# Two-layer modulated transformer with two attention branches and sixteen routed experts

A Trainium2 kernel in Tile, and a series of changes to it. Each change is traced through the code, then its result is given.

Each of the two layers projects the normalised input, runs two attention branches, merges them with sigmoid gates, applies an output projection and layer norm, and then routes tokens to sixteen experts. Large products go through `gemm3`, which takes both operands already split into an fp32r high part and a low part and accumulates three matmuls per contraction step in PSUM. Before the router is used, a fold scales `wrt` by the modulation columns and subtracts its mean, so that the router logits can be taken from `x1`, with the row's `st[1]` and the vector `rrow` applied later. SBUF and PSUM tiles come from tagged pools whose slots rotate, and Tile orders the accesses of a tile from its access history, except the `y2` stores that `tc.declare_no_dep` exempts from each other; `tc.issue_after` adds pure issue-order edges. Experts split their weights as they go, and an `If` block handles tokens beyond an expert's capacity.

## The inputs

The reference program's inputs, by name, type and shape:

~~~text
x: float32 [1, 512, 1024]
c: float32 [1, 1024]
w_ada: float32 [2, 1024, 6144]
b_ada: float32 [2, 6144]
w_in: float32 [2, 1024, 5120]
q_norm_g: float32 [2, 64]
k_norm_g: float32 [2, 64]
w_branch_a: float32 [2, 512, 1024]
w_branch_b: float32 [2, 256, 1024]
w_out: float32 [2, 1024, 1024]
ln1_g: float32 [2, 1024]
ln1_b: float32 [2, 1024]
w_router: float32 [1024, 16]
router_bias: float32 [16]
w_exp_gate: float32 [2, 16, 1024, 256]
w_exp_up: float32 [2, 16, 1024, 256]
w_exp_down: float32 [2, 16, 256, 1024]
ln2_g: float32 [2, 1024]
ln2_b: float32 [2, 1024]
~~~

## The kernel

This version passes the check below. Parts that the changes do not touch are left out, as marked.

~~~python
from contextlib import ExitStack
import numpy as np
import concourse.bass as bass
import concourse.tile as tile
from concourse import mybir
F32 = mybir.dt.float32
F32R = mybir.dt.float32r
BF16 = mybir.dt.bfloat16
I32 = mybir.dt.int32
AF = mybir.ActivationFunctionType
OP = mybir.AluOpType
X = mybir.AxisListType.X
PSUM = bass.MemoryType.PSUM
DRAM = bass.MemoryType.DRAM
P = 128
S = 512
D = 1024
NT = S // P
DEPTH = 2
HD = 64
NE = 16
NG = 4
CAP = 128
LIM = CAP
ALPHA = float((2.0 * DEPTH) ** 0.25)
LN_EPS = 1e-5
RMS_EPS = 1e-6
FAR = 1.0e6
NEG = -1.0e30
_COLS = {}
def constants():
    parts = []
    off = [0]
    def add(name, a):
        a = np.asarray(a, np.float32).reshape(P, -1)
        _COLS[name] = (off[0], a.shape[1])
        off[0] += a.shape[1]
        parts.append(a)
# ... lines 39 to 42 left out
    col = np.tile(np.arange(64), S // 64).astype(np.float32)
# ... lines 44 to 51 left out
    def bias(g, dist, valid):
        b = -slope[4 * g:4 * g + 4, None, None] * dist[None].astype(np.float32)
        b = np.where(valid[None], b, np.float32(NEG))
        return b[[0, 2, 1, 3]].transpose(1, 0, 2)
# ... lines 56 to 61 left out
    add("tp1", np.tile(np.arange(1, NT + 1), (P, 1)))
    add("iota", np.tile(p, (P, 1)))
    add("low", np.tile(np.tril(np.ones((4, 4)), -1).reshape(1, 16), (P, 1)))
# ... lines 65 to 70 left out
def build(tc, A, out, dbg=None):
    nc = tc.nc
    dbg = dbg or {}
    with ExitStack() as es:
        pool = lambda **k: es.enter_context(tc.tile_pool(**k))
# ... lines 76 to 84 left out
        V, ACT, PE, PO, SY = nc.vector, nc.scalar, nc.tensor, nc.gpsimd, nc.sync
        def f4(name, shape, dt=F32):
            return fp.tile([P] + list(shape), dt, tag="f4", name=name)
        def e8(name, shape, dt=F32):
            return ep.tile([P] + list(shape), dt, tag="e8", name=name)
        def sc(name, shape, dt=F32, p=P):
            return sp.tile([p] + list(shape), dt, tag="sc", name=name)
        def small(name, shape, dt=F32, bufs=4, p=P):
            return sm.tile([p] + list(shape), dt, tag=name, name=name, bufs=bufs)
        def pmm(shape, name="mm"):
            return ps.tile(shape, F32, tag="mm", name=name, bufs=2)
        def ptp(shape, name="tp", dt=F32):
            return ps.tile(shape, dt, tag="tp", name=name, bufs=2)
        def pat(shape, name="at"):
            return ps.tile(shape, F32, tag="at", name=name, bufs=4)
        def tcols(t):
            return slice(t * P, (t + 1) * P)
        def dump(name, ap, view):
            if name in dbg:
                SY.dma_start(view(dbg[name]), ap)
        cond = cst.tile([P, 8], F32, name="cond")
# ... lines 106 to 116 left out
        for n in ("ident", "tokp", "tp1", "low", "mhalf"):
            o, w = _COLS[n]
            t = cst.tile([P, w], F32, name="c_" + n)
# ... lines 120 to 122 left out
        one = cst.tile([P, 1], F32, name="one")
        V.memset(one, 1.0)
        identr = cst.tile([P, P], F32R, name="identr")
        V.tensor_copy(identr, ident)
        trib = cst.tile([P, P], BF16, name="trib")
        PO.dma_start(trib, csrc[:, _COLS["tri"][0]:_COLS["tri"][0] + P])
        oneb = cst.tile([P, P], BF16, name="oneb")
        V.memset(oneb, 1.0)
        low = ct["low"].rearrange("p (i j) -> p i j", i=4)[:, None]
        selr = cst.tile([P, 2, P], F32R, name="selr")
        mhalf = ct["mhalf"]
        selc = sc("selc", [2, P])
        ACT.dma_start(selc, csrc[:, _COLS["sel"][0]:_COLS["sel"][0] + 2 * P].rearrange("p (a b) -> p a b", a=2))
        V.tensor_copy(selr, selc)
        iotab = cst.tile([P, P], BF16, name="iotab")
        PO.dma_start(iotab, csrc[:, _COLS["iota"][0]:_COLS["iota"][0] + P])
        brows = sc("brows", [P])
        ACT.dma_start(brows[0:96, :], A["b_ada"].rearrange("l (c n) -> (l c) n", n=P))
        bcol = cst.tile([P, 96], F32, name="bcol")
        pb = ptp([P, 96])
        PE.transpose(pb, brows[0:96, :], ident[0:96, 0:96])
        V.tensor_copy(bcol, pb)
        wrt = cst.tile([P, 8, NE], F32, name="wrt")
        rbias = cst.tile([P, NE], F32, name="rbias")
        ACT.dma_start(rbias, A["router_bias"][None, :].to_broadcast([P, NE]))
        y2 = dr.tile([2 * S, D], F32, name="y2")
        mcol = {(l, k): cst.tile([P, 8], F32, name=f"mc{l}_{k}") for l in range(DEPTH) for k in range(6)}
        moddr = {(l, k): dr.tile([1, D], F32, name=f"mod{l}_{k}") for l in range(DEPTH) for k in range(2, 6)}
        xdr = dr.tile([S, D], F32, name="xdr")
        def wraw(src, shape, tag="raw"):
            if tag in ("f4", "row"):
                n = 1024 // shape[1]
                raws = [(fp if tag == "f4" else rp).tile([P, n] + shape[1:], F32, tag=tag, name="raw4") for _ in range(shape[0] // n)]
                for i, raw in enumerate(raws):
                    SY.dma_start(raw, src[:, i * n:(i + 1) * n])
                return lambda s: raws[s.start // n][:, s.start % n:s.start % n + s.stop - s.start]
            raw = wp.tile([P] + shape, F32, tag="raw", name="raw", bufs=NRAW) if tag == "raw" else e8("raw8", shape)
            SY.dma_start(raw, src)
            return lambda s: raw[:, s]
        def wsplit(src, shape, big=False, tag="raw", behind=(), pool=()):
            raw = src if callable(src) else wraw(src, shape, tag)
            a = shape[0]
            h = 512 // shape[1] if shape[1] < 512 else 1
            hs = []
            if big:
                h = a // 2
                Hb = e8("wHb", shape, F32R)
                Lb = e8("wLb", shape, F32R)
            for i in range(a // h):
                s = slice(i * h, (i + 1) * h)
                if big:
                    H, L = Hb[:, s], Lb[:, s]
                else:
                    H = wp.tile([P, h] + shape[1:], F32R, tag="wH", name="wH", bufs=NWH)
                    L = wp.tile([P, h] + shape[1:], F32R, tag="wL", name="wL", bufs=NWH)
                with ExitStack() as order:
                    for z in behind:
                        order.enter_context(tc.issue_after(z.ins))
                    ACT.copy(H, raw(s))
                    (PO if i in pool else V).tensor_tensor(L, raw(s), H.bitcast(F32), op=OP.subtract)
                hs.append((H, L))
            return lambda k, c: tuple(z[:, k % h, c] for z in hs[k // h])
        def gemm3(o, ks, lf, rf):
            n = len(ks)
            for i, k in enumerate(ks):
                lH, lL = lf(k)
                rH, rL = rf(k)
                PE.matmul(o, lhsT=lH, rhs=rH, start=(i == 0), stop=False)
                PE.matmul(o, lhsT=lH, rhs=rL, start=False, stop=False)
                PE.matmul(o, lhsT=lL, rhs=rH, start=False, stop=(i == n - 1))
        def row_load(src):
            r = rp.tile([P, D], F32, tag="row", name="row")
            ACT.dma_start(r, src.to_broadcast([P, D]))
            return r
        def ada_raw(l, c, h, m, tag="raw"):
            if tag == "e8":
                raw = e8("eraw", [m, 512])
            else:
                raw = wp.tile([P, m, 512], F32, tag="raw", name="araw", bufs=NRAW)
            SY.dma_start(raw, A["w_ada"][l, h * m * P:(h + 1) * m * P, c * 512:(c + 1) * 512]
                         .rearrange("(k p) n -> p k n", p=P))
            return raw
        def ada_mac(acc, raw, k0, m, first, skip=0):
            for k in range(skip, m):
                ck = cond[:, k0 + k:k0 + k + 1]
                if first and k == skip:
                    last = V.tensor_scalar(acc, raw[:, k, :], ck, None, op0=OP.mult)
                else:
                    last = V.scalar_tensor_tensor(acc, raw[:, k, :], ck, acc, op0=OP.mult, op1=OP.add)
            return last
        def ada_acc(l, c):
            acc = sp.tile([P, 512], F32, tag="acc", name="acc", bufs=2)
            for h in range(2):
                ada_mac(acc, ada_raw(l, c, h, 4), 4 * h, 4, h == 0)
            return acc
        def ada_cols(lhs, rhs, n):
            p = pat([P, 4], "adap")
            for i in range(8):
                o = 64 * (i % 2)
                for k in range(n):
                    PE.matmul(p[o:o + 64, i // 2:i // 2 + 1], lhsT=lhs(k)[:, i * 64:(i + 1) * 64], rhs=rhs(k),
                              start=(k == 0), stop=(k == n - 1))
            return p
        def ada_col(l, c, acc, part=None):
# ... lines 227 to 233 left out
            if c % 2 == 1 and kind >= 2:
# ... lines 235 to 238 left out
                PO.dma_start(moddr[l, kind].rearrange("o (k n) -> (o k) n", n=P), r[0:8, :])
        def pool_rsqrt(name, src, eps, mult, n):
            r = small(name, [n])
            PO.tensor_scalar(r, src, mult, eps, op0=OP.mult, op1=OP.add)
            PO.tensor_tensor(r, r, mhalf[:, :n], op=OP.pow)
            return r
        def parts(src, lo, hi):
            if not isinstance(src, list):
                return [(src[:, lo:hi], slice(lo, hi))]
            r = []
            for i in range(2):
                a, b = max(lo, 512 * i), min(hi, 512 * i + 512)
                if a < b:
                    r.append((src[i][:, a - 512 * i:b - 512 * i], slice(a, b)))
            return r
        def stats(src):
            st = small("st", [2, 6])
            for i in range(2):
                V.bn_stats(st[:, i, :], parts(src, i * 512, (i + 1) * 512)[0][0])
            mv = small("mv", [2])
            V.bn_aggr(mv, st.rearrange("p a b -> p (a b)"))
            r = pool_rsqrt("rstd", mv[:, 1:2], LN_EPS, 1.0, 1)
            nb = small("nb", [1])
            PO.tensor_scalar(nb, mv[:, 0:1], r, -1.0, op0=OP.mult, op1=OP.mult)
            return mv[:, 0:1], r, nb
        issued = {}
        def norm(src, name, g, b, st=None, cut=None):
            cut = cut or CUT
            m, r, nb = st or stats(src)
            n = f4(name, [D])
            for p, z in parts(src, cut, D):
                issued["act"] = ACT.activation(n[:, z], p, AF.Identity, bias=nb, scale=r)
            for p, z in parts(src, 0, cut):
                V.scalar_tensor_tensor(n[:, z], p, m, g[:, z], op0=OP.subtract, op1=OP.mult)
            a, z = slice(0, cut), slice(cut, D)
            issued["dve"] = V.scalar_tensor_tensor(n[:, a], n[:, a], r, b[:, a], op0=OP.mult, op1=OP.add)
            if cut < D:
                PO.tensor_tensor(n[:, z], n[:, z], g[:, z], op=OP.mult)
                PO.tensor_tensor(n[:, z], n[:, z], b[:, z], op=OP.add)
            return n
        def plain(src, dst, st=None):
            m, r, nb = st or stats(src)
            ACT.activation(dst, src, AF.Identity, bias=nb, scale=r)
        def transposes(src, dst, n, w=P):
            for i in range(n):
                PE.transpose(dst[:, i, :], src(i), ident)
        def split_ps(p, H, L):
            ACT.copy(H, p)
            return V.tensor_sub(L, p, H.bitcast(F32))
        def w_block(l, c):
            return wsplit(A["w_in"][l][:, c:c + 256].rearrange("(k p) n -> p k n", p=P), [8, 256])
        def head_first(xt):
# ... lines 291 to 300 left out
            for c in (2, 3, 0, 1):
                raw = ada_raw(0, c, 0, 4, tags.pop(0))
                part = ada_cols(lambda k: raw[:, k], lambda k: cond[:, k:k + 1], NPE)
                acc = sp.tile([P, 512], F32, tag="acc", name="acc", bufs=2)
# ... lines 305 to 312 left out
            def apply(k):
                z, H, L = (u[k // 2][:, k % 2, :] for u in (zT, hH, hL))
                i = V.tensor_scalar(z, z, mcol[0, 1][:, k:k + 1], mcol[0, 0][:, k:k + 1], op0=OP.mult, op1=OP.add)
                ACT.copy(H, z)
                (PO if k % 2 else V).tensor_tensor(L, z, H.bitcast(F32), op=OP.subtract)
                return i
            W = w_block(0, 0)
# ... lines 320 to 326 left out
        def head_next(l):
            hH = [f4(f"hH{i}", [2, S], F32R) for i in range(4)]
            hL = [f4(f"hL{i}", [2, S], F32R) for i in range(4)]
            def tile_in(t, x, st):
                z = f4("hn", [D])
                plain(x, z, st)
                F = f4("hF", [8, P])
# ... lines 334 to 345 left out
        def layer(l, hH, hL, W0, after=None):
            def hcol(k, s):
                return hH[k // 2][:, k % 2, s], hL[k // 2][:, k % 2, s]
            def wblk(c):
                return w_block(l, c)
# ... lines 351 to 374 left out
            for b in range(3):
                W = wblk(256 * b) if b else W0
# ... lines 377 to 386 left out
            def ada_step():
                acc = ada_acc(l + todo[0] // 12, todo[0] % 12) if todo else None
                if done:
                    c, prev = done.pop()
                    ada_col(l + c // 12, c % 12, prev)
                if todo:
                    done.append((todo.pop(0), acc))
            qB, kB, vB = [], [], []
            def perm(ap, g, b):
                if g == 0:
                    return ap[..., tcols(b)]
                return ap.rearrange("p (t c) -> p c t", c=4)[:, b, :]
            def fill_b():
                for g in range(3):
                    qkb = e8("qkB", [4, S])
                    for which, lst in ((0, qB), (1, kB)):
                        W = wblk(768 + 768 * which + 256 * g)
# ... lines 404 to 412 left out
                    W = wblk(2304 + 256 * g)
# ... lines 414 to 431 left out
            def fill_g():
                for j in range(4):
                    dst = e8("gate", [4, S])
                    for b in range(2):
                        W = wblk(3072 + 512 * j + 256 * b)
                        for c in range(2):
                            p = pmm([P, S])
                            gemm3(p, range(8), lambda k: W(k, slice(c * P, (c + 1) * P)), lambda k: hcol(k, slice(0, S)))
                            ACT.copy(dst[:, 2 * b + c, :], p)
                            yield
                        ada_step()
                    gates.append(dst)
            fillb, fillg = fill_b(), fill_g()
            def step(f, n=1):
                for _ in range(n):
                    next(f, None)
# ... lines 448 to 452 left out
            QK = {}
# ... lines 454 to 479 left out
            def qk_trans(t):
                q2, k2 = QK.pop(t)
                for u in range(2):
                    p = ptp([P, 4, P], dt=F32R)
                    for i in range(4):
                        PE.transpose(p[:, i, :], q2[:, 4 * u + i].rearrange("p a d -> p (a d)"), identr)
                    ACT.copy(qT[u][:, :, tcols(t)], p.bitcast(F32))
                p = ptp([P, 4, P], dt=F32R)
                for i in range(4):
                    PE.transpose(p[:, i, :], k2[:, i // 2, i % 2].rearrange("p a d -> p (a d)"), identr)
                ACT.copy(kTH[:, :, tcols(t)], p[:, 0:2, :].bitcast(F32))
                V.tensor_copy(kTL[:, :, tcols(t)], p[:, 2:4, :].bitcast(F32))
# ... lines 492 to 503 left out
            PR, AV = {}, {}
# ... lines 505 to 518 left out
            def a_trans(h, t):
                if t == 0:
                    AV[h] = [rp.tile([P, 2, S], F32, tag="row", name=f"pT{i}") for i in range(2)]
                pT = AV[h]
                pp = PR.pop((h, t))
                p = ptp([P, 4, P])
                transposes(lambda i: pp[:, i * P:(i + 1) * P], p, 4)
                ACT.copy(pT[0][:, :, tcols(t)], p[:, 0:2, :])
                V.tensor_copy(pT[1][:, :, tcols(t)], p[:, 2:4, :])
            def a_out(h):
                kv = h // 4
                pT = AV.pop(h)
                o = 64 * (h % 2)
                if h % 2 == 0:
                    AV["p"] = pat([P, S], "av")
                av = AV["p"]
                for kt in range(NT):
                    PE.matmul(av[o:o + 64, :], lhsT=vA[:, kt, kv * HD:(kv + 1) * HD], rhs=pT[kt // 2][:, kt % 2, :],
                              start=(kt == 0), stop=(kt == NT - 1))
                if h % 2 == 1:
                    ACT.copy(aT[h // 4][:, (h // 2) % 2, :], av)
            units = [(h, t) for h in range(8) for t in range(NT)]
            LAG = 2
# ... lines 542 to 555 left out
            for g, w in ((0, 1024), (1, 1024)):
                o = _COLS[f"bias{g}"][0]
                bt = rp.tile([P, w], F32, tag="row", name="biasB")
# ... lines 559 to 564 left out
            PB, OB = {}, {}
            def b_segs(g, b):
                if g:
                    return [(b, 0, P)]
                lo = max(0, P * b - 64)
                r = []
                for z in (b, b + 1):
                    a0, a1 = max(0, P * z - 64), min(S, P * z + 64)
                    r.append((z, a0 - lo, a1 - a0))
                return r
# ... lines 575 to 627 left out
            LAG = 2
# ... lines 629 to 635 left out
            rows = [rp.tile([P, 2, S], F32, tag="row", name=f"st{i}")[0:4] for i in range(2)]
            nat = sc("nat", [2, 3, NT, 4])
            for q, src in enumerate((nmB, dB)):
                V.tensor_copy(nat[:, q, 0], src[:, 0])
                for g in (1, 2):
# ... lines 641 to 643 left out
                    r = rows[q][:, g - 1, :]
                    ACT.copy(r, p[0:4, :])
                    p = ptp([P, NT, 4])
                    for t in range(NT):
                        PE.transpose(p[:, t, :], r[:, tcols(t)], ident[0:4, 0:4])
                    V.tensor_copy(nat[:, q, g], p)
            nm, dn = nat[:, 0], nat[:, 1]
            all3 = lambda z: z[:, None].to_broadcast([P, 3, NT, 4])
            zt = small("zt", [NT, 4], bufs=1)
            V.tensor_tensor(zt, nm[:, 0], nm[:, 1], op=OP.min)
            V.tensor_tensor(zt, zt, nm[:, 2], op=OP.min)
            V.tensor_tensor(nm, all3(zt), nm, op=OP.subtract)
            last = ACT.activation(nm, nm, AF.Exp)
            V.tensor_mul(dn, dn, nm)
            V.tensor_add(zt, dn[:, 0], dn[:, 1])
            V.tensor_add(zt, zt, dn[:, 2])
            V.reciprocal(zt, zt)
            whl = sc("whl", [3, NT, 2, 4], F32)
            V.tensor_mul(nm, nm, all3(zt))
            hi = sc("whi", [3, NT, 4], F32R)
            V.tensor_copy(hi, nm)
            V.tensor_copy(whl[:, :, :, 0], hi.bitcast(F32))
            V.tensor_sub(whl[:, :, :, 1], nm, hi.bitcast(F32))
            wrow = [rp.tile([P, 2, S], F32R, tag="row", name=f"wr{i}")[0:8] for i in range(2)]
            wrow = [wrow[0][:, 0, :], wrow[0][:, 1, :], wrow[1][:, 0, :]]
            for g in range(3):
                p = ptp([P, S])
                for t in range(NT):
                    PE.transpose(p[0:8, tcols(t)], whl[:, g, t].rearrange("p a b -> p (a b)"), ident)
                ACT.copy(wrow[g], p[0:8, :])
            aH = [f4(f"aH{i}", [2, S], F32R) for i in range(2)]
            aL = [f4(f"aL{i}", [2, S], F32R) for i in range(2)]
            for i in range(2):
                ACT.copy(aH[i], aT[i])
                V.tensor_sub(aL[i], aT[i], aH[i].bitcast(F32))
            ACT.dma_start(wrt, A["w_router"].rearrange("(k p) e -> p k e", p=P))
            ones = sc("ones", [P])
            V.memset(ones, 1.0)
            wsh = sc("wsh", [8, NE])
            col = lambda k: mcol[l, k][:, :, None].to_broadcast([P, 8, NE])
            V.tensor_mul(wsh, wrt, col(3))
            V.tensor_mul(wrt, wrt, col(4))
            wk = sc("wk", [2, NE])
            for i, w in enumerate((wrt, wsh)):
                V.reduce_sum(wk[:, i], w.rearrange("p k e -> p e k"), axis=X)
            pr = ptp([P, 2, NE])
            PE.matmul(pr, lhsT=ones, rhs=wk, start=True, stop=True)
            rrow = small("rrow", [NE], bufs=1)
            V.tensor_copy(rrow, pr[:, 1])
            V.scalar_tensor_tensor(wrt, pr[:, 0:1].to_broadcast([P, 8, NE]), -1.0 / D, wrt, op0=OP.mult, op1=OP.add)
            step(fillg, 100)
            for j in (0, 2, 1, 3):
                for b in range(2):
                    with tc.issue_after(last.ins):
                        ACT.activation(gates[j][:, 2 * b:2 * b + 2], gates[j][:, 2 * b:2 * b + 2], AF.Sigmoid)
            wa = A["w_branch_a"][l]
# ... lines 700 to 702 left out
            def join():
                for i in range(2):
                    for g in range(3):
                        p = pat([P, S], "fb")
                        PE.matmul(p, lhsT=selr[0:8, i, :], rhs=wrow[g], start=True, stop=True)
                        V.tensor_mul(oB[g][:, i, :], oB[g][:, i, :], p)
                    PO.tensor_tensor(oB[0][:, i, :], oB[0][:, i, :], oB[1][:, i, :], op=OP.add)
                    V.tensor_add(oB[0][:, i, :], oB[0][:, i, :], oB[2][:, i, :])
                    dump(f"bT{l}", oB[0][:, i, :], lambda a: a[i * P:(i + 1) * P])
                    ACT.copy(bH[:, i, :], oB[0][:, i, :])
                    V.tensor_sub(bL[:, i, :], oB[0][:, i, :], bH[:, i, :].bitcast(F32))
            for b in range(2):
                if b == 1:
                    join()
                WA = wsplit(wa[:, 512 * b:512 * b + 512].rearrange("(k p) n -> p k n", p=P), [4, 512])
                for c in range(4):
                    p = (pat if c in PAPAT else pmm)([P, S], "pa")
                    gemm3(p, range(4), lambda k: WA(k, slice(c * P, (c + 1) * P)),
                          lambda k: (aH[k // 2][:, k % 2, :], aL[k // 2][:, k % 2, :]))
                    V.tensor_mul(gates[b][:, c, :], p, gates[b][:, c, :])
            mH = [f4(f"mH{i}", [2, S], F32R) for i in range(4)]
            mL = [f4(f"mL{i}", [2, S], F32R) for i in range(4)]
            for b in range(2):
                WB = wsplit(wb[:, 512 * b:512 * b + 512].rearrange("(k p) n -> p k n", p=P), [2, 512])
                for c in range(4):
                    ch = 4 * b + c
                    p = (pat if c in PBPAT else pmm)([P, S], "pb")
                    gemm3(p, range(2), lambda k: WB(k, slice(c * P, (c + 1) * P)), lambda k: (bH[:, k, :], bL[:, k, :]))
                    ga, gb = gates[b][:, c, :], gates[2 + b][:, c, :]
                    V.tensor_mul(gb, p, gb)
                    (PO if c in PBPO else V).tensor_tensor(ga, ga, gb, op=OP.add)
                    dump(f"mT{l}", ga, lambda a: a[ch * P:(ch + 1) * P])
                    Hm, Lm = mH[ch // 2][:, ch % 2, :], mL[ch // 2][:, ch % 2, :]
                    ACT.copy(Hm, ga)
                    V.tensor_sub(Lm, ga, Hm.bitcast(F32))
            r_g1 = row_load(moddr[l, 2])
            r_g = row_load(A["ln1_g"][l:l + 1, :])
            r_b = row_load(A["ln1_b"][l:l + 1, :])
            xr = []
            for t in range(NT):
                z = f4(f"xr{t}", [D])
                ACT.dma_start(z, (A["x"][0] if l == 0 else xdr)[tcols(t), :])
                ACT.mul(z, z, ALPHA)
                xr.append(z)
            WO = [wsplit(A["w_out"][l][:, 256 * b:256 * b + 256].rearrange("(k p) n -> p k n", p=P), [8, 256], big=(b >= 2), pool=WOPO[b])
                  for b in range(4)]
            r_sc2 = row_load(moddr[l, 4])
            r_sh2 = row_load(moddr[l, 3])
            lg = pat([P, NT, NE], "lg")
            rt = lambda n, shape: small("rt_" + n, shape, bufs=1)
            sco = rt("sco", [NT, NE])
            h2d = dr.tile([S, D], F32, name=f"h2d{l}")
            x1 = []
            def out_block(t, b):
                cb = slice(256 * b, 256 * b + 256)
                p = (pat if b in OPAT else pmm)([P, 256], "mo")
                gemm3(p, range(8), lambda k: (mH[k // 2][:, k % 2, tcols(t)], mL[k // 2][:, k % 2, tcols(t)]),
                      lambda k: WO[b](k, slice(0, 256)))
                y = sc("mix", [256])
                V.tensor_mul(y, p, r_g1[:, cb])
                PO.tensor_tensor(xr[t][:, cb], xr[t][:, cb], y, op=OP.add)
            def tile_x1(t):
                for b in range(1, 4):
                    out_block(t, b)
                n = norm(xr[t], "x1", r_g, r_b)
                dump(f"x1_{l}", n, lambda a: a[tcols(t)])
                x1.append(n)
                hT = f4("x1T", [8, P])
                for q in range(2):
                    p = ptp([P, 4, P])
                    transposes(lambda i: n[:, (4 * q + i) * P:(4 * q + i + 1) * P], p, 4)
                    ACT.copy(hT[:, 4 * q:4 * q + 4, :], p)
                for k in range(8):
                    PE.matmul(lg[:, t, :], lhsT=hT[:, k, :], rhs=wrt[:, k, :], start=(k == 0), stop=(k == 7))
            def tile_h2(t):
                n = x1[t]
                st = stats(n)
                V.scalar_tensor_tensor(sco[:, t], lg[:, t], st[1], rrow, op0=OP.mult, op1=OP.add)
                n2 = norm(n, "h2", r_sc2, r_sh2, st, CUTH)
                dump(f"h2_{l}", n2, lambda a: a[tcols(t)])
                SY.dma_start(h2d[tcols(t), :], n2)
                ACT.mul(n, n, ALPHA)
            for t in range(NT):
                out_block(t, 0)
            for t in range(NT + HLAG):
                if t < NT:
                    tile_x1(t)
                if t >= HLAG:
                    tile_h2(t - HLAG)
            PRE = {}
            def x_src(e, w):
                if (e, w) in PRE:
                    return PRE.pop((e, w))
                return A["w_exp_" + w][l, e].rearrange("(k p) n -> p k n", p=P)
            x_shape = lambda w: [2, D] if w == "down" else [8, 256]
            for e, w, tag in AHEADW:
                PRE[e, w] = wraw(x_src(e, w), x_shape(w), tag)
            ACT.activation(sco, sco, AF.Sigmoid)
            sel = rt("sel", [NT, NE])
            V.tensor_add(sel, sco, rbias[:, None, :].to_broadcast([P, NT, NE]))
            NTG = NT * NG
            g4 = lambda z: z.rearrange("p t (g e) -> p (t g) e", g=NG)
            cmp = sc("cmp", [2, NTG, 4, 4])
            def ranks(v, n, dst):
                d, e = cmp[:, 0, 0:n], cmp[:, 1, 0:n]
                V.tensor_tensor(d, v[:, :, None, :].to_broadcast([P, n, 4, 4]), v[:, :, :, None].to_broadcast([P, n, 4, 4]),
                                op=OP.subtract)
                V.scalar_tensor_tensor(e, d, 0.0, low.to_broadcast([P, n, 4, 4]), op0=OP.is_equal, op1=OP.mult)
                V.scalar_tensor_tensor(d, d, 0.0, e, op0=OP.is_gt, op1=OP.add)
                V.reduce_sum(dst, d, axis=X)
            rank = rt("rank", [NTG, 4])
            ranks(g4(sel), NTG, rank)
            top = rt("top", [NTG, 4])
            V.scalar_tensor_tensor(top, rank, 2.0, g4(sel), op0=OP.is_lt, op1=OP.mult)
            gs = rt("gs", [NT, NG])
            V.reduce_sum(gs.rearrange("p t g -> p (t g)"), top, axis=X)
            gr = rt("gr", [NT, NG])
            ranks(gs, NT, gr)
            V.scalar_tensor_tensor(rank, gr.rearrange("p t g -> p (t g)")[:, :, None].to_broadcast([P, NTG, 4]), 8.0, rank,
                                   op0=OP.mult, op1=OP.add)
            te = lambda z: z.rearrange("p (t g) e -> p t (g e)", t=NT)
            asgb = small("asgb", [NT, NE], BF16, bufs=1)
            V.tensor_scalar(asgb, te(rank), 2.0, None, op0=OP.is_lt)
            o1, o2 = rt("o1", [NTG, 4]), rt("o2", [NTG, 4])
            for k, o in enumerate((o1, o2)):
                V.tensor_scalar(o, rank, float(k), None, op0=OP.is_equal)
            pos = pat([P, NT + 1, NE], "pos")
# ... lines 830 to 880 left out
            XE, XS, WD = {}, {}, {}
            def x_load(e):
                xe = f4("xe", [D])
                PO.memset(xe, 0.0)
                PO.indirect_dma_start(
                    out=xe, out_offset=None, in_=h2d,
                    in_offset=bass.IndirectOffsetOnAxis(ap=tidx[:, e:e + 1], axis=0),
                    bounds_check=S - 1, oob_is_err=False)
                XE[e] = xe
            def x_split(e):
                xe = XE.pop(e)
                xH = f4("xH", [8, P], F32R)
                xL = f4("xL", [8, P], F32R)
                for q in range(2):
                    p = ptp([P, 4, P])
                    transposes(lambda i: xe[:, (4 * q + i) * P:(4 * q + i + 1) * P], p, 4)
                    split_ps(p, xH[:, 4 * q:4 * q + 4, :], xL[:, 4 * q:4 * q + 4, :])
                XS[e] = xH, xL
            def x_prod(e, w):
                xH, xL = XS[e]
                W = wsplit(x_src(e, w), x_shape(w))
                p = pmm([P, 256])
                gemm3(p, range(8), lambda k: (xH[:, k, :], xL[:, k, :]), lambda k: W(k, slice(0, 256)))
                return p
            def x_gate(e):
                p = x_prod(e, "gate")
                a = sc("ea", [256])
                ACT.activation(a, p, AF.Silu)
                WD[e] = a
            def x_up(e):
                a = WD[e]
                p = x_prod(e, "up")
                XS.pop(e)
                V.tensor_mul(a, a, p)
                W = wsplit(x_src(e, "down"), x_shape("down"), big=True, behind=[order1] if e < 2 else [])
                WD[e] = a, W
            def x_down(e):
                a, W = WD.pop(e)
                p = ptp([P, 2, P])
                transposes(lambda i: a[:, i * P:(i + 1) * P], p, 2)
                eH = sc("eH", [2, P], F32R)
                eL = sc("eL", [2, P], F32R)
                marks = [split_ps(p, eH, eL)]
                keep = e >= NE - NKEEP
                ye = rp.tile([P, D], F32, tag="row", name="yk") if keep else f4("ye", [D])
                for j in range(2):
                    js = slice(512 * j, 512 * j + 512)
                    p = pmm([P, 512])
                    gemm3(p, range(2), lambda k: (eH[:, k, :], eL[:, k, :]), lambda k: W(k, js))
                    marks.append(V.tensor_mul(ye[:, js], p, r_g2[:, js]))
                if keep:
                    YE.append(ye)
                    return marks
                st = PO.indirect_dma_start(
                    out=y2, out_offset=bass.IndirectOffsetOnAxis(ap=vidx[:, e:e + 1], axis=0),
                    in_=ye, in_offset=None, bounds_check=2 * S - 1, oob_is_err=False)
                for o in y_ins:
                    tc.declare_no_dep(st.ins, o.ins, reason="rows are distinct")
                y_ins.append(st)
            G = f4("G", [NKEEP, NT, P])
            def keep_weights():
                for i in range(NKEEP):
                    e = NE - NKEEP + i
                    we = rt("we", [2, NT])
                    for k, o in enumerate((o1, o2)):
                        V.tensor_mul(we[:, k], te(o)[:, :, e], gm[:, k])
                        V.tensor_sub(gm[:, k], gm[:, k], we[:, k])
                    V.tensor_add(we[:, 0], we[:, 0], we[:, 1])
                    a = sc("ae", [NT, P])
                    p = ptp([P, NT, P])
                    for t in range(NT):
                        V.tensor_scalar(a[:, t], iotab, posf[:, t, e:e + 1], we[:, 0, t:t + 1], op0=OP.is_equal, op1=OP.mult)
                        PE.transpose(p[:, t], a[:, t], ident)
                    ACT.copy(G[:, i], p)
            def overflow():
                rv = nc.values_load(cnti[0:1, 0:1], min_val=0, max_val=S,
                                    skip_runtime_bounds_check_because="a count of tokens")
                with tc.If(rv > LIM):
                    ovf = te(top)
                    for k, o in enumerate((o1, o2)):
                        V.tensor_mul(tmp, te(o), go[:, k, :, None].to_broadcast([P, NT, NE]))
                        if k == 0:
                            V.tensor_copy(ovf, tmp)
                        else:
                            V.tensor_add(ovf, ovf, tmp)
                    with tc.For_i(0, NE, 1) as e:
                        fg = wp.tile([P, 8, 256], F32, tag="raw", name="fg", bufs=NRAW)
                        SY.dma_start(fg, A["w_exp_gate"][l][bass.ds(e, 1)].rearrange("o (k p) n -> p (o k) n", p=P))
                        fu = wp.tile([P, 8, 256], F32, tag="raw", name="fu", bufs=NRAW)
                        SY.dma_start(fu, A["w_exp_up"][l][bass.ds(e, 1)].rearrange("o (k p) n -> p (o k) n", p=P))
                        fd = wp.tile([P, 2, D], F32, tag="raw", name="fd", bufs=NRAW)
                        SY.dma_start(fd, A["w_exp_down"][l][bass.ds(e, 1)].rearrange("o (k p) n -> p (o k) n", p=P))
                        for t in range(NT):
                            xe = rp.tile([P, D], F32, tag="row", name="fx")
                            SY.dma_start(xe, h2d[tcols(t), :])
                            xT = rp.tile([P, 8, P], F32, tag="row", name="fxT")
                            for q in range(2):
                                p = ptp([P, 4, P])
                                transposes(lambda i: xe[:, (4 * q + i) * P:(4 * q + i + 1) * P], p, 4)
                                V.tensor_copy(xT[:, 4 * q:4 * q + 4, :], p)
                            pg = pmm([P, 256])
                            pu = pmm([P, 256])
                            for q, w in ((pg, fg), (pu, fu)):
                                for k in range(8):
                                    PE.matmul(q, lhsT=xT[:, k, :], rhs=w[:, k, :], start=(k == 0), stop=(k == 7))
                            fm = rp.tile([P, D], F32, tag="row", name="fm")
                            a = fm[:, 0:256]
                            ACT.activation(a, pg, AF.Silu)
                            V.tensor_mul(a, a, pu)
                            V.tensor_scalar(a, a, ovf[:, t, 0:1], None, op0=OP.mult)
                            p = ptp([P, 2, P])
                            transposes(lambda i: a[:, i * P:(i + 1) * P], p, 2)
                            aT2 = fm[:, 256:512].rearrange("p (k n) -> p k n", k=2)
                            V.tensor_copy(aT2, p)
                            for j in range(2):
                                js = slice(512 * j, 512 * j + 512)
                                py = pmm([P, 512])
                                for k in range(2):
                                    PE.matmul(py, lhsT=aT2[:, k, :], rhs=fd[:, k, js], start=(k == 0), stop=(k == 1))
                                yt = fm[:, 512:1024]
                                V.tensor_mul(yt, py, r_g2[:, js])
                                V.tensor_add(x1[t][:, js], x1[t][:, js], yt)
                        sh = sel
                        V.tensor_copy(sh[:, :, 0:NE - 1], ovf[:, :, 1:NE])
                        V.tensor_copy(ovf[:, :, 0:NE - 1], sh[:, :, 0:NE - 1])
            for e in range(AHEAD):
# ... lines 1007 to 1027 left out
            def rows_in(n):
                for _ in range(2 * n):
                    t, k, y = ys.pop(0)
                    (PO if t >= PROWS else V).scalar_tensor_tensor(x1[t], y, gm[:, k, t:t + 1], x1[t], op0=OP.mult, op1=OP.add)
            if SPLIT[0]:
                rows_in(SPLIT[0])
# ... lines 1034 to 1042 left out
            Y, XO = {}, {}
            def combine(t):
                y = [pat([P, 512], "y") for _ in range(2)]
                for j in range(2):
                    js = slice(512 * j, 512 * j + 512)
                    PE.matmul(y[j], lhsT=ident, rhs=x1[t][:, js], start=True, stop=False)
                    for i in range(NKEEP):
                        PE.matmul(y[j], lhsT=G[:, i, t, :], rhs=YE[i][:, js], start=False, stop=(i == NKEEP - 1))
                Y[t] = y, stats(y)
            def finish(t):
                y, st = Y.pop(t)
                n = norm(y, "xo", r_g, r_b, st, CUT2)
                SY.dma_start((xdr if nxt else out[0])[tcols(t), :], n)
                XO[t] = n, nxt and stats(n)
            for i in range(NT + 2):
# ... lines 1058 to 1061 left out
                if nxt and i >= 2:
                    nxt[2](i - 2, *XO.pop(i - 2))
            return nxt and (*nxt[:2], W0, issued["dve"])
        h = head_first(xt)
        for l in range(DEPTH):
            h = layer(l, *h)
NF4 = 16
NE8 = 5
NROW = 5
SPLIT = (1, 1, 0, 2)
PROWS = 4
EKEEP = 2
EIF = 5
HLAG = 0
CUTH = 896
WOPO = ((), (), (), ())
PAPAT = ()
PBPAT = ()
PBPO = (1, 3)
OPAT = (1, 3)
NKEEP = 2
NRAW = 4
AHEADW = ((0, "gate", "raw"), (0, "up", "raw"), (0, "down", "raw"), (1, "gate", "raw"), (1, "up", "f4"), (1, "down", "f4"), (2, "gate", "e8"), (2, "up", "e8"))
RLAG = 1
RSTEP = 1
AHEAD = 2
CUT = 896
NPE = 1
CUT2 = 1024
ADA = ((4, 5, 8, 9, 6, 7, 10, 11, 14, 15, 12, 13, 16, 17), (8, 9, 6, 7, 10, 11))
NWH = 6
_INS = ["x", "c", "w_ada", "b_ada", "w_in", "q_norm_g", "k_norm_g", "w_branch_a", "w_branch_b", "w_out",
        "ln1_g", "ln1_b", "w_router", "router_bias", "w_exp_gate", "w_exp_up", "w_exp_down", "ln2_g", "ln2_b"]
def kernel(**inputs):
    import concourse.bacc as bacc
    from concourse.bass_utils import run_bass_kernel_spmd
    nc = bacc.Bacc("TRN2", target_bir_lowering=False, num_devices=1)
    arrays, A = {}, {}
    for name in _INS:
        a = np.ascontiguousarray(inputs[name])
        arrays[f"in_{name}"] = a
        A[name] = nc.dram_tensor(f"in_{name}", a.shape, mybir.dt.from_np(a.dtype), kind="ExternalInput").ap()
    a = constants()
    arrays["in_consts"] = a
    A["consts"] = nc.dram_tensor("in_consts", a.shape, F32, kind="ExternalInput").ap()
    out = nc.dram_tensor("out_0", (1, S, D), F32, kind="ExternalOutput").ap()
# ... lines 1108 to 1112 left out
~~~

## The check

Each version is built for the chip and then run in the instruction-level simulator with its race detector on. The run must end, and the outputs must be finite and agree with the reference within bounds. A version can fail by a data race (a PSUM bank conflict among them), a semaphore race, a deadlock, NaN or inf, wrong values, a read of memory that it has not written, or a refusal by the build. The simulator fills memory that was never written with NaN and refuses most reads of bytes that still belong to an earlier tile. Tile gives a tile its slot at its first write; tiles of one tag take their slots in the order in which the code first writes them, while other ready work may be reordered; a deadlock over slots is found when the kernel is built.

## Change 1, to the kernel above

~~~diff
--- before.py
+++ after.py
@@ -730,11 +730,25 @@
                     gemm3(p, range(2), lambda k: WB(k, slice(c * P, (c + 1) * P)), lambda k: (bH[:, k, :], bL[:, k, :]))
                     ga, gb = gates[b][:, c, :], gates[2 + b][:, c, :]
                     V.tensor_mul(gb, p, gb)
-                    (PO if c in PBPO else V).tensor_tensor(ga, ga, gb, op=OP.add)
+                    (PO if c % 2 else V).tensor_tensor(ga, ga, gb, op=OP.add)
                     dump(f"mT{l}", ga, lambda a: a[ch * P:(ch + 1) * P])
                     Hm, Lm = mH[ch // 2][:, ch % 2, :], mL[ch // 2][:, ch % 2, :]
                     ACT.copy(Hm, ga)
                     V.tensor_sub(Lm, ga, Hm.bitcast(F32))
+            ACT.dma_start(wrt, A["w_router"].rearrange("(k p) e -> p k e", p=P))
+            ones = sc("ones", [P])
+            V.memset(ones, 1.0)
+            wsh = sc("wsh", [8, NE])
+            col = lambda k: mcol[l, k][:, :, None].to_broadcast([P, 8, NE])
+            V.tensor_mul(wsh, wrt, col(3))
+            V.tensor_mul(wrt, wrt, col(4))
+            pr = ptp([P, 2, NE])
+            for i, w in enumerate((wrt, wsh)):
+                for k in range(8):
+                    PE.matmul(pr[:, i], lhsT=ones, rhs=w[:, k, :], start=(k == 0), stop=(k == 7))
+            rrow = small("rrow", [NE], bufs=1)
+            V.tensor_copy(rrow, pr[:, 1])
+            V.scalar_tensor_tensor(wrt, pr[:, 0:1].to_broadcast([P, 8, NE]), -1.0 / D, wrt, op0=OP.mult, op1=OP.add)
             r_g1 = row_load(moddr[l, 2])
             r_g = row_load(A["ln1_g"][l:l + 1, :])
             r_b = row_load(A["ln1_b"][l:l + 1, :])
~~~

The change adds a second router fold after the branch merge, reloading `wrt`, rebuilding `rrow` and summing by accumulating matmuls into `pr`, and selects the Pool adds by `c % 2`. Two things are to be checked: whether the reload of `wrt` follows every access of the earlier fold, so the scaling applies once, and whether `pr[:, 0]` keeps its sums when the second group starts in its bank.

The reload `ACT.dma_start(wrt, ...)` writes the whole tile. Ahead of it in the code stand the earlier fold's accesses of `wrt`: its load, two `V.tensor_mul`, one `V.reduce_sum` and the closing `V.scalar_tensor_tensor`. Tile holds all of them in the tile's access history, so the DMA waits for the last, and the new `V.tensor_mul` lines wait for the DMA. The weights are raw again when `col(4)` scales them, once. The first `rrow` is only written, so its single slot (`bufs=1`) is free for the second, and `tile_h2` reads the rebound name.

`pr` is 2 × 16 fp32, 128 bytes per partition, in one bank. Tile keeps accesses of one bank of a tile in code order, so all eight matmuls of `i = 0` precede the `start=True` of `i = 1`. The Trainium skill's page "PSUM — Partial Sum Buffer" states that such a start clears the bank's written-bits and leaves its data. Columns 0 to 15 keep their finished sums.

`c % 2` picks 1 and 3, the members of `PBPO`.

Verdict: it passes the check.

Result: the version passed the check.

## Change 2, to the kernel above

~~~diff
--- before.py
+++ after.py
@@ -676,21 +676,6 @@
             for i in range(2):
                 ACT.copy(aH[i], aT[i])
                 V.tensor_sub(aL[i], aT[i], aH[i].bitcast(F32))
-            ACT.dma_start(wrt, A["w_router"].rearrange("(k p) e -> p k e", p=P))
-            ones = sc("ones", [P])
-            V.memset(ones, 1.0)
-            wsh = sc("wsh", [8, NE])
-            col = lambda k: mcol[l, k][:, :, None].to_broadcast([P, 8, NE])
-            V.tensor_mul(wsh, wrt, col(3))
-            V.tensor_mul(wrt, wrt, col(4))
-            wk = sc("wk", [2, NE])
-            for i, w in enumerate((wrt, wsh)):
-                V.reduce_sum(wk[:, i], w.rearrange("p k e -> p e k"), axis=X)
-            pr = ptp([P, 2, NE])
-            PE.matmul(pr, lhsT=ones, rhs=wk, start=True, stop=True)
-            rrow = small("rrow", [NE], bufs=1)
-            V.tensor_copy(rrow, pr[:, 1])
-            V.scalar_tensor_tensor(wrt, pr[:, 0:1].to_broadcast([P, 8, NE]), -1.0 / D, wrt, op0=OP.mult, op1=OP.add)
             step(fillg, 100)
             for j in (0, 2, 1, 3):
                 for b in range(2):
@@ -716,7 +701,7 @@
                     join()
                 WA = wsplit(wa[:, 512 * b:512 * b + 512].rearrange("(k p) n -> p k n", p=P), [4, 512])
                 for c in range(4):
-                    p = (pat if c in PAPAT else pmm)([P, S], "pa")
+                    p = pmm([P, S])
                     gemm3(p, range(4), lambda k: WA(k, slice(c * P, (c + 1) * P)),
                           lambda k: (aH[k // 2][:, k % 2, :], aL[k // 2][:, k % 2, :]))
                     V.tensor_mul(gates[b][:, c, :], p, gates[b][:, c, :])
@@ -726,15 +711,29 @@
                 WB = wsplit(wb[:, 512 * b:512 * b + 512].rearrange("(k p) n -> p k n", p=P), [2, 512])
                 for c in range(4):
                     ch = 4 * b + c
-                    p = (pat if c in PBPAT else pmm)([P, S], "pb")
+                    p = pmm([P, S])
                     gemm3(p, range(2), lambda k: WB(k, slice(c * P, (c + 1) * P)), lambda k: (bH[:, k, :], bL[:, k, :]))
                     ga, gb = gates[b][:, c, :], gates[2 + b][:, c, :]
                     V.tensor_mul(gb, p, gb)
-                    (PO if c in PBPO else V).tensor_tensor(ga, ga, gb, op=OP.add)
+                    (PO if c % 2 else V).tensor_tensor(ga, ga, gb, op=OP.add)
                     dump(f"mT{l}", ga, lambda a: a[ch * P:(ch + 1) * P])
                     Hm, Lm = mH[ch // 2][:, ch % 2, :], mL[ch // 2][:, ch % 2, :]
                     ACT.copy(Hm, ga)
                     V.tensor_sub(Lm, ga, Hm.bitcast(F32))
+            ACT.dma_start(wrt, A["w_router"].rearrange("(k p) e -> p k e", p=P))
+            ones = sc("ones", [P])
+            V.memset(ones, 1.0)
+            wsh = sc("wsh", [8, NE])
+            col = lambda k: mcol[l, k][:, :, None].to_broadcast([P, 8, NE])
+            V.tensor_mul(wsh, wrt, col(3))
+            V.tensor_mul(wrt, wrt, col(4))
+            pr = ptp([P, 2, NE])
+            for i, w in enumerate((wrt, wsh)):
+                for k in range(8):
+                    PE.matmul(pr[:, i], lhsT=ones, rhs=w[:, k, :], start=(k == 0), stop=(k == 7))
+            rrow = small("rrow", [NE], bufs=1)
+            V.tensor_copy(rrow, pr[:, 1])
+            V.scalar_tensor_tensor(wrt, pr[:, 0:1].to_broadcast([P, 8, NE]), -1.0 / D, wrt, op0=OP.mult, op1=OP.add)
             r_g1 = row_load(moddr[l, 2])
             r_g = row_load(A["ln1_g"][l:l + 1, :])
             r_b = row_load(A["ln1_b"][l:l + 1, :])
@@ -744,7 +743,7 @@
                 ACT.dma_start(z, (A["x"][0] if l == 0 else xdr)[tcols(t), :])
                 ACT.mul(z, z, ALPHA)
                 xr.append(z)
-            WO = [wsplit(A["w_out"][l][:, 256 * b:256 * b + 256].rearrange("(k p) n -> p k n", p=P), [8, 256], big=(b >= 2), pool=WOPO[b])
+            WO = [wsplit(A["w_out"][l][:, 256 * b:256 * b + 256].rearrange("(k p) n -> p k n", p=P), [8, 256], big=(b >= 2))
                   for b in range(4)]
             r_sc2 = row_load(moddr[l, 4])
             r_sh2 = row_load(moddr[l, 3])
@@ -755,13 +754,15 @@
             x1 = []
             def out_block(t, b):
                 cb = slice(256 * b, 256 * b + 256)
-                p = (pat if b in OPAT else pmm)([P, 256], "mo")
+                p = pmm([P, 256])
                 gemm3(p, range(8), lambda k: (mH[k // 2][:, k % 2, tcols(t)], mL[k // 2][:, k % 2, tcols(t)]),
                       lambda k: WO[b](k, slice(0, 256)))
                 y = sc("mix", [256])
                 V.tensor_mul(y, p, r_g1[:, cb])
                 PO.tensor_tensor(xr[t][:, cb], xr[t][:, cb], y, op=OP.add)
-            def tile_x1(t):
+            for t in range(NT):
+                out_block(t, 0)
+            for t in range(NT):
                 for b in range(1, 4):
                     out_block(t, b)
                 n = norm(xr[t], "x1", r_g, r_b)
@@ -771,24 +772,16 @@
                 for q in range(2):
                     p = ptp([P, 4, P])
                     transposes(lambda i: n[:, (4 * q + i) * P:(4 * q + i + 1) * P], p, 4)
-                    ACT.copy(hT[:, 4 * q:4 * q + 4, :], p)
+                    c = ACT.copy(hT[:, 4 * q:4 * q + 4, :], p)
                 for k in range(8):
                     PE.matmul(lg[:, t, :], lhsT=hT[:, k, :], rhs=wrt[:, k, :], start=(k == 0), stop=(k == 7))
-            def tile_h2(t):
-                n = x1[t]
                 st = stats(n)
                 V.scalar_tensor_tensor(sco[:, t], lg[:, t], st[1], rrow, op0=OP.mult, op1=OP.add)
-                n2 = norm(n, "h2", r_sc2, r_sh2, st, CUTH)
+                n2 = norm(n, "h2", r_sc2, r_sh2, st)
                 dump(f"h2_{l}", n2, lambda a: a[tcols(t)])
                 SY.dma_start(h2d[tcols(t), :], n2)
+                order0 = [issued["act"], issued["dve"]]
                 ACT.mul(n, n, ALPHA)
-            for t in range(NT):
-                out_block(t, 0)
-            for t in range(NT + HLAG):
-                if t < NT:
-                    tile_x1(t)
-                if t >= HLAG:
-                    tile_h2(t - HLAG)
             PRE = {}
             def x_src(e, w):
                 if (e, w) in PRE:
@@ -912,7 +905,7 @@
                 p = x_prod(e, "up")
                 XS.pop(e)
                 V.tensor_mul(a, a, p)
-                W = wsplit(x_src(e, "down"), x_shape("down"), big=True, behind=[order1] if e < 2 else [])
+                W = wsplit(x_src(e, "down"), x_shape("down"), big=True, behind=order0 if e == 0 else [order1] if e == 1 else [])
                 WD[e] = a, W
             def x_down(e):
                 a, W = WD.pop(e)
@@ -1072,13 +1065,6 @@
 PROWS = 4
 EKEEP = 2
 EIF = 5
-HLAG = 0
-CUTH = 896
-WOPO = ((), (), (), ())
-PAPAT = ()
-PBPAT = ()
-PBPO = (1, 3)
-OPAT = (1, 3)
 NKEEP = 2
 NRAW = 4
 AHEADW = ((0, "gate", "raw"), (0, "up", "raw"), (0, "down", "raw"), (1, "gate", "raw"), (1, "up", "f4"), (1, "down", "f4"), (2, "gate", "e8"), (2, "up", "e8"))
~~~

The change moves the router fold after the merge with accumulating matmuls into `pr`, takes the branch and output product tiles from `pmm`, merges `tile_h2` into the tile loop and queues expert 0's down split behind `order0`. Two things are to be checked: whether both groups in `pr` hold complete sums when read, and whether the splits behind `order0` get their `e8` slots without a cyclic wait.

`pr` is one `ptp` tile of 2 × 16 fp32 columns, so both groups share a bank. Tile keeps accesses of that bank in code order: eight matmuls over `wrt[:, k, :]`, then eight over `wsh[:, k, :]`. The second group's `start=True` clears written-bits, not data (the Trainium skill, "PSUM — Partial Sum Buffer"), and no matmul of the first group is left to overwrite a sum. `V.tensor_copy(rrow, pr[:, 1])` and the closing `V.scalar_tensor_tensor` wait for the matmuls, so both read complete sums.

After the loop, `order0` names the ACT instruction and the last Vector instruction of `norm(n, "h2", ...)` at `t = 3`. That norm writes an `f4` tile, reads `n`, its statistics and two `row` tiles, and stands before `x_up(0)`. None of its instructions needs an `e8` slot, so the edges from the two copies and two subtractions only point backwards. The four `e8` tiles of `w_out` blocks 2 and 3 are last read in `out_block`, earlier still. Of `NE8 = 5` slots, expert 2's two raw tiles then hold two, which leaves three for `wHb` and `wLb`.

Verdict: it passes the check.

Result: the version passed the check.

## Change 3, on top of change 2

~~~diff
--- before.py
+++ after.py
@@ -159,7 +159,7 @@
             raw = wp.tile([P] + shape, F32, tag="raw", name="raw", bufs=NRAW) if tag == "raw" else e8("raw8", shape)
             SY.dma_start(raw, src)
             return lambda s: raw[:, s]
-        def wsplit(src, shape, big=False, tag="raw", behind=(), pool=()):
+        def wsplit(src, shape, big=False, tag="raw", behind=()):
             raw = src if callable(src) else wraw(src, shape, tag)
             a = shape[0]
             h = 512 // shape[1] if shape[1] < 512 else 1
@@ -179,7 +179,7 @@
                     for z in behind:
                         order.enter_context(tc.issue_after(z.ins))
                     ACT.copy(H, raw(s))
-                    (PO if i in pool else V).tensor_tensor(L, raw(s), H.bitcast(F32), op=OP.subtract)
+                    V.tensor_sub(L, raw(s), H.bitcast(F32))
                 hs.append((H, L))
             return lambda k, c: tuple(z[:, k % h, c] for z in hs[k // h])
         def gemm3(o, ks, lf, rf):
@@ -905,7 +905,7 @@
                 p = x_prod(e, "up")
                 XS.pop(e)
                 V.tensor_mul(a, a, p)
-                W = wsplit(x_src(e, "down"), x_shape("down"), big=True, behind=order0 if e == 0 else [order1] if e == 1 else [])
+                W = wsplit(x_src(e, "down"), x_shape("down"), big=True, behind=[order1] if e < 2 else [])
                 WD[e] = a, W
             def x_down(e):
                 a, W = WD.pop(e)
@@ -1065,6 +1065,13 @@
 PROWS = 4
 EKEEP = 2
 EIF = 5
+HLAG = 0
+CUTH = 896
+WOPO = ((), (), (), ())
+PAPAT = ()
+PBPAT = ()
+PBPO = (1, 3)
+OPAT = (1, 3)
 NKEEP = 2
 NRAW = 4
 AHEADW = ((0, "gate", "raw"), (0, "up", "raw"), (0, "down", "raw"), (1, "gate", "raw"), (1, "up", "f4"), (1, "down", "f4"), (2, "gate", "e8"), (2, "up", "e8"))
~~~

The change drops the `pool` parameter from `wsplit`, puts every low-part subtraction in it on Vector, queues expert 0's down split behind `order1`, and restores seven constants. Two things are to be checked: whether `order1` is bound before `x_up(0)` runs and can issue without waiting on that split's `e8` tiles, and whether every remaining call of `wsplit` fits the shorter signature.

For shape `[2, D]`, `wsplit` takes `h = 1`, so the split in `x_up(0)` is two `ACT.copy` and two subtractions into one `wHb` and one `wLb`. The kernel printed at the top evaluates the identical expression `[order1] if e < 2 else []` at `e == 0`, which requires `order1` to be bound there. Neither diff edits a line that binds `order1` or calls `x_up`, so the name is bound here too.

The edge constrains issue on `order1`'s own engine and adds no data wait. The `e8` tiles keep the printed kernel's code order: four for `w_out` blocks 2 and 3, two raw tiles for expert 2, then `wHb` and `wLb`. The moved fold, the `pmm` products and the merged tile loop take no `e8` tile, so they put nothing new between `order1` and those slots.

The printed calls of `wsplit` in `w_block`, `WA`, `WB`, `WO`, `x_prod` and `x_up` pass at most `big` and `behind`. `pool` was `()` in all of them, so each subtraction already ran on Vector. The seven restored constants have no printed reader.

Verdict: it passes the check.

Result: the version passed the check.

## Change 4, on top of change 2

This one passes the check and is taken as given; later changes start from it.

~~~diff
--- before.py
+++ after.py
@@ -143,6 +143,7 @@
         PE.transpose(pb, brows[0:96, :], ident[0:96, 0:96])
         V.tensor_copy(bcol, pb)
         wrt = cst.tile([P, 8, NE], F32, name="wrt")
+        ACT.dma_start(wrt, A["w_router"].rearrange("(k p) e -> p k e", p=P))
         rbias = cst.tile([P, NE], F32, name="rbias")
         ACT.dma_start(rbias, A["router_bias"][None, :].to_broadcast([P, NE]))
         y2 = dr.tile([2 * S, D], F32, name="y2")
@@ -159,7 +160,7 @@
             raw = wp.tile([P] + shape, F32, tag="raw", name="raw", bufs=NRAW) if tag == "raw" else e8("raw8", shape)
             SY.dma_start(raw, src)
             return lambda s: raw[:, s]
-        def wsplit(src, shape, big=False, tag="raw", behind=(), pool=()):
+        def wsplit(src, shape, big=False, tag="raw", behind=()):
             raw = src if callable(src) else wraw(src, shape, tag)
             a = shape[0]
             h = 512 // shape[1] if shape[1] < 512 else 1
@@ -179,7 +180,7 @@
                     for z in behind:
                         order.enter_context(tc.issue_after(z.ins))
                     ACT.copy(H, raw(s))
-                    (PO if i in pool else V).tensor_tensor(L, raw(s), H.bitcast(F32), op=OP.subtract)
+                    V.tensor_sub(L, raw(s), H.bitcast(F32))
                 hs.append((H, L))
             return lambda k, c: tuple(z[:, k % h, c] for z in hs[k // h])
         def gemm3(o, ks, lf, rf):
~~~

## Change 5, on top of change 4

~~~diff
--- before.py
+++ after.py
@@ -143,7 +143,6 @@
         PE.transpose(pb, brows[0:96, :], ident[0:96, 0:96])
         V.tensor_copy(bcol, pb)
         wrt = cst.tile([P, 8, NE], F32, name="wrt")
-        ACT.dma_start(wrt, A["w_router"].rearrange("(k p) e -> p k e", p=P))
         rbias = cst.tile([P, NE], F32, name="rbias")
         ACT.dma_start(rbias, A["router_bias"][None, :].to_broadcast([P, NE]))
         y2 = dr.tile([2 * S, D], F32, name="y2")
~~~

The change removes the load of `wrt` from setup, leaving the load inside `layer` as the only one. Two things are to be checked: whether every read of `wrt` comes after the load in its own layer, and whether the second layer's load waits for the first layer's last router matmul that reads `wrt`.

`wrt` comes from `cst.tile([P, 8, NE], F32, name="wrt")` and gets its slot at its first write, which is now the load in `layer`, after the merge loop. The printed readers are the two `V.tensor_mul` lines, the eight matmuls with `w` bound to `wrt`, the closing `V.scalar_tensor_tensor`, and `PE.matmul(lg[:, t, :], lhsT=hT[:, k, :], rhs=wrt[:, k, :], ...)`. All of them follow the load in the code of their own layer, and Tile makes them wait for its completion. The load writes all 128 partitions and all 8 × 16 columns, so no unwritten element is read.

Layer 0 issues eight router matmuls for each of `NT = 4` tiles, 32 reads of the folded `wrt`. Layer 1's load writes the same tile, so Tile records a write after those reads and holds the DMA until the last of the 32 has finished. Raw weights then replace the folded ones, and the fold scales them with `mcol[1, 3]` and `mcol[1, 4]`; nothing of layer 0's scaling is carried over.

Verdict: it passes the check.

Result: the version passed the check.
